# A change to a kernel

A Trainium2 kernel in raw Bass. Each change is traced through the code before it is run; then its result is given, and at the end why.

## The inputs

From the reference program:

~~~python
D_MODEL = 2048
BATCH = 1
SEQ = 256
DEPTH = 1
DEC_BATCH = 8
DEC_SEQ = 4
PAST_LEN = 2048
PAGE_SIZE = 128
MIX_WIDTH = D_MODEL
MLSTM_WIDTH = MIX_WIDTH // 2
MLSTM_HEADS = 4
MLSTM_HEAD_DIM = MLSTM_WIDTH // MLSTM_HEADS
MLSTM_CHUNK = 64
SSM_WIDTH = MIX_WIDTH - MLSTM_WIDTH
SSM_GROUP = 16
SSM_GROUPS = SSM_WIDTH // SSM_GROUP
SSM_STATE = 64
PLE_DIM = 256
PEER_HEADS = 8
PEER_KEYS = 128
PEER_EXPERTS = PEER_KEYS * PEER_KEYS
PEER_TOPK = 16
PEER_KEY_DIM = 128
PEER_BLOCK = 128
EPS = 1e-6
OFF_Q = 0
OFF_K = OFF_Q + MLSTM_WIDTH
OFF_V = OFF_K + MLSTM_WIDTH
OFF_O = OFF_V + MLSTM_WIDTH
OFF_I = OFF_O + MLSTM_WIDTH
OFF_F = OFF_I + MLSTM_HEADS
OFF_U = OFF_F + MLSTM_HEADS
IN_COLS = OFF_U + SSM_WIDTH
kernel_name = 'hymba_mlstm_s5_peer_decode_step'
~~~

The reference program's inputs, by name, type and shape:

~~~text
x_prompt: float32 [1, 256, 2048]
x_sample: float32 [8, 4, 2048]
state_mlstm_C: float32 [1, 8, 4, 256, 256]
state_mlstm_n: float32 [1, 8, 4, 256]
state_mlstm_m: float32 [1, 8, 4]
state_ssm_re: float32 [1, 8, 64, 64]
state_ssm_im: float32 [1, 8, 64, 64]
p_prompt: float32 [1, 1, 256, 256]
p_sample: float32 [1, 8, 4, 256]
norm_mix: float32 [1, 2048]
w_in: float32 [1, 2048, 5128]
b_igate: float32 [1, 4]
b_fgate: float32 [1, 4]
mlstm_norm: float32 [1, 1024]
ssm_A_re: float32 [1, 64, 64]
ssm_A_im: float32 [1, 64, 64]
ssm_B_re: float32 [1, 64, 64, 16]
ssm_B_im: float32 [1, 64, 64, 16]
ssm_C_re: float32 [1, 64, 16, 64]
ssm_C_im: float32 [1, 64, 16, 64]
ssm_D: float32 [1, 64, 16]
ssm_log_dt: float32 [1, 64]
w_glu: float32 [1, 1024, 1024]
b_glu: float32 [1, 1024]
w_out: float32 [1, 2048, 2048]
norm_ffn: float32 [1, 2048]
peer_w_q: float32 [1, 2048, 1024]
peer_keys: float32 [1, 8, 2, 128, 64]
peer_u: float32 [1, 16384, 2048]
peer_v: float32 [1, 16384, 2048]
norm_ple: float32 [1, 2048]
w_ple_gate: float32 [1, 2048, 2048]
w_ple_proj: float32 [1, 256, 2048]
norm_final: float32 [2048]
~~~

## The kernel

This version passes the check below. Parts that the changes do not touch are left out, as marked.

~~~python
from contextlib import ExitStack
import itertools
import math
import concourse.bass as bass
from concourse import mybir
F32 = mybir.dt.float32
F32R = mybir.dt.float32r
U32 = mybir.dt.uint32
ALU = mybir.AluOpType
ACT = mybir.ActivationFunctionType
AX = mybir.AxisListType
P = 128
D = 2048
KD = D // P
TP, NB, NS = 256, 8, 4
# ... lines 16 to 31 left out
O_Z = 2 * NJ * T
# ... lines 33 to 48 left out
    def do(self, ins, sem=None):
        s = self.chain if sem is None else sem
        ins.then_inc(s, 1)
        self.n[s.name] = self.n.get(s.name, 0) + 1
        self.open[s.name] = s
    def settle(self):
        for name, s in self.open.items():
            n = self.n[name]
            if self.per is not None:
                i, per = self.per
                self.eng.wait_ge(s, i * per.get(name, 0) + n)
            else:
                self.eng.wait_ge(s, n)
        self.open = {}
# ... lines 63 to 70 left out
def build(nc, ins, outs):
    ctx = ExitStack()
    with ctx:
        def sb(name, shape, dt=F32):
# ... lines 75 to 80 left out
        def sem(name):
            if name not in sems:
                sems[name] = ctx.enter_context(nc.semaphore(name))
            return sems[name]
# ... lines 85 to 104 left out
        banks = ctx.enter_context(nc.psum_tensor("ps", [P, 4096], F32))
        ps = [banks[:, 512 * i:512 * (i + 1)] for i in range(8)]
# ... lines 107 to 117 left out
        natural = [ring[:, 0, 2048 * s:2048 * s + 2048] for s in range(2)]
        part_h = alias("part_h", ring_at + 16384, 4, 512)
        part_l = alias("part_l", ring_at + 16384 + 8192, 4, 512)
        act_h = alias("act_h", sb_at["gel"], 2, TP)
        act_l = alias("act_l", sb_at["ex3"], 2, TP)
        identr = alias("identr", sb_at["m0"], P)
        def wk(off, *shape):
            n = math.prod(shape)
            ap = work[:, off:off + n]
            if len(shape) == 2:
                ap = ap.rearrange("p (a b) -> p a b", b=shape[1])
            elif len(shape) == 3:
                ap = ap.rearrange("p (a b c) -> p a b c", b=shape[1], c=shape[2])
            return ap
# ... lines 132 to 137 left out
        xin = wk(O_Z, 3, D)
# ... lines 139 to 167 left out
        def dve_squares(v, n, added):
            acc, sq, before = nT[:, 0, :], nT[:, 1, :], n // 2
            def one(i, c, s):
                h = low[:, ds(i * (2 * T) + c * T, T)]
                v.wait_ge(sem(added), i * 2 + (c + 1))
                if isinstance(i, int) and (i, c) == (0, 0):
                    v.tensor_tensor(acc, h, h, ALU.mult).then_inc(sem("acc_done"), 1)
# ... lines 175 to 178 left out
                v.tensor_tensor(acc, acc, sq, ALU.add).then_inc(sem("acc_done"), 1)
# ... lines 180 to 212 left out
        def dve_norm(v, o, n, high=None, lo=None):
            v.wait_ge(sem("ss_done"), n + 1)
            o.do(v.tensor_scalar(rs[:], ps[7][:, 0:T], 1.0 / D, EPS, ALU.mult, ALU.add), sem("ms_ready"))
# ... lines 216 to 231 left out
        def act_norm_high(act, o, n, high, beside=None):
            for k in range(KD):
# ... lines 234 to 236 left out
                o.do(act.copy(high[:, k, :], gel[:, k % 2, :]), sem("n_high"))
# ... lines 238 to 271 left out
        def tile_pair(sp, name, src, i):
            base = TRIPLE[name][0]
            for s in range(2):
# ... lines 275 to 278 left out
                sp.dma_start(natural[s].rearrange("p (k n) -> p k n", n=P), src(i, s)).then_inc(sem(f"nat_in{s}"), 16)
# ... lines 280 to 311 left out
        def high_parts(act, o, name, evac, per, only_first=False, ahead=False):
            base, _ = TRIPLE[name]
            def quarter(i, c, s, head):
                act.wait_ge(sem(f"nat_in{s}"), i * 16 + 16 * ((base + c) // 2 + 1))
                for q in range(4):
# ... lines 317 to 319 left out
                    o.do(act.copy(part_h[:, q, :], natural[s][:, 512 * k:512 * k + 512]), sem("high_done"))
# ... lines 321 to 325 left out
        def low_parts(v, o, name, bank, evac, per, only_first=False, ahead=False):
            base, _ = TRIPLE[name]
            def quarter(i, c, s, head):
                for q in range(4):
                    v.wait_ge(sem("high_done"), i * 8 + (4 * (base + c) + q + 1))
                    k = part_of(name, q)
                    src = natural[s][:, 512 * k:512 * k + 512] if bank is None else bank(q)
# ... lines 333 to 341 left out
        def dve_s5_setup(v, o):
# ... lines 343 to 381 left out
            o.do(v.tensor_tensor(t, fre, fim, ALU.add))
# ... lines 383 to 386 left out
            o.do(v.tensor_scalar(k, are, 1.0, None, ALU.subtract))
# ... lines 388 to 393 left out
            o.do(v.tensor_tensor(fre, fre, c, ALU.add))
            o.do(v.tensor_tensor(fim, fim, k, ALU.subtract))
# ... lines 396 to 400 left out
            o.do(v.tensor_scalar(rows8, ps[5][0:8, 0:T], gb8[:, 0:1], None, ALU.add), sem("gate_copied"))
# ... lines 402 to 410 left out
            for q, op in ((0, ALU.subtract), (1, ALU.add)):
# ... lines 412 to 417 left out
        def cmul_add(v, o, dst, a, src, tmp):
            o.do(v.tensor_tensor(tmp[0], a[0], src[0], ALU.mult))
            o.do(v.tensor_tensor(tmp[1], a[1], src[1], ALU.mult))
            o.do(v.tensor_tensor(tmp[2], a[0], src[1], ALU.mult))
            o.do(v.tensor_tensor(tmp[3], a[1], src[0], ALU.mult))
            o.settle()
            o.do(v.tensor_tensor(dst[0], dst[0], tmp[0], ALU.add))
            o.do(v.tensor_tensor(dst[1], dst[1], tmp[2], ALU.add))
            o.settle()
            o.do(v.tensor_tensor(dst[0], dst[0], tmp[1], ALU.subtract))
            o.do(v.tensor_tensor(dst[1], dst[1], tmp[3], ALU.add))
            o.settle()
        def cmul(v, o, dst, a, src, tmp):
            o.do(v.tensor_tensor(tmp[0], a[0], src[0], ALU.mult))
            o.do(v.tensor_tensor(tmp[1], a[1], src[1], ALU.mult))
            o.do(v.tensor_tensor(tmp[2], a[0], src[1], ALU.mult))
            o.do(v.tensor_tensor(tmp[3], a[1], src[0], ALU.mult))
            o.settle()
            o.do(v.tensor_tensor(dst[0], tmp[0], tmp[1], ALU.subtract))
            o.do(v.tensor_tensor(dst[1], tmp[2], tmp[3], ALU.add))
            o.settle()
        CMUL = 8
        def dve_s5_scan(v, o):
# ... lines 441 to 449 left out
            smp = [s[:, :, TP:T].rearrange("p j (b s) -> p s j b", s=NS) for s in st]
            s0 = [s0T[:, q, :].rearrange("p (b j) -> p j b", j=NJ) for q in range(2)]
            aB = [bc(x, NB) for x in a]
            for s in range(NS):
                src = s0 if s == 0 else [x[:, s - 1] for x in smp]
                cmul_add(v, o, [x[:, s] for x in smp], aB, src, [t[:, :, 0:NB] for t in tS])
            chk = [s[:, :, 0:TP].rearrange("p j (k t) -> p t j k", t=CH) for s in st]
# ... lines 457 to 462 left out
            end = [s[:, :, CH - 1:TP:CH] for s in st]
# ... lines 464 to 479 left out
            for q in range(2):
                o.do(v.tensor_copy(send[:, q, 0, :], st[q][:, :, TP - 1]))
                o.do(v.tensor_copy(send[:, q, 1:1 + NB, :],
                                   st[q][:, :, TP + NS - 1:T:NS].rearrange("p j b -> p b j")))
# ... lines 484 to 510 left out
        def smp4(x):
            return x[:, :, TP:T].rearrange("p h (b s) -> p h b s", s=NS)
# ... lines 513 to 516 left out
        def sp_mlstm(sp):
            sp.wait_ge(sem("sout_ready"), 1)
            for q, (a, b) in enumerate(((5, 10), (6, 11))):
# ... lines 520 to 558 left out
        def pe_mlstm(pe):
# ... lines 560 to 563 left out
            for g in range(12):
                arr, rest = divmod(g, 6)
                i, half = divmod(rest, 2)
# ... lines 567 to 569 left out
                for j in range(4):
                    m = pe.transpose(ps[g % 4][0:n, j * P:(j + 1) * P],
                                     zT[:, 8 + 8 * arr + 4 * half + j, t0:t0 + n], ident[:])
# ... lines 573 to 575 left out
            for q, row in enumerate((rI, r7)):
                for i, (t0, n) in enumerate(TOK):
# ... lines 578 to 584 left out
            def products_with_q(h):
# ... lines 586 to 594 left out
                for c in range(2):
                    m = pe.matmul(ps[0][0:TS, 384:384 + TS], ks[c][:, TP:T], qs[c][:, TP:T], start=(c == 0), stop=(c == 1))
# ... lines 597 to 607 left out
            for h in range(H):
# ... lines 609 to 613 left out
                def both(bank, lhs, before):
# ... lines 615 to 618 left out
                    return pe.matmul(bank[:, TP:T], lhs(2), S[0:TS, 384:416], start=False, stop=True)
                def den_before(bank):
                    for c in range(2):
                        pe.matmul(bank[:, TP:T], ones[:], qn[:, 2 + c, hs, :], start=(c == 0), stop=False)
                both(ps[1], lambda i: ones[0:TOK[i][1], :], den_before).then_inc(sem("den_done"), 1)
                for e in range(2):
                    c0 = h * DH + e * P
                    def num_before(bank):
                        pe.wait_ge(sem("qc_copied"), h + 1)
                        pe.matmul(bank[:, TP:T], nbs[0:TS, e * P:(e + 1) * P], ident[0:TS, 0:TS], start=True, stop=False)
# ... lines 629 to 662 left out
        def act_mlstm(act, o):
            act.wait_ge(sem("n0_done"), 1)
            o.do(act.copy(n0T.rearrange("p a b c -> p (a b c)"), ps[4][:, 0:64]), sem("n0_copied"))
            for g in range(12):
                arr, rest = divmod(g, 6)
                i, half = divmod(rest, 2)
# ... lines 669 to 671 left out
                o.do(act.copy(dst[0:n, i, 512 * half:512 * half + 512], ps[g % 4][0:n, 0:512]), sem("tok_copied"))
            act.wait_ge(sem("m_ready"), 1)
            o.settle()
            o.do(act.activation(r2, r6, ACT.Exp, scale=-1.0))
            o.do(act.activation(w0, w0, ACT.Exp))
            o.do(act.activation(r7, r7, ACT.Exp), sem("wk_ready"))
            def weights_of(h):
                S = S_[h % 2]
                act.wait_ge(sem("sarg_ready"), h + 1)
                o.do(act.activation(S[:, 0:384], S[:, 0:384], ACT.Exp, scale=-1.0))
                o.do(act.activation(S[0:TS, 384:416], S[0:TS, 384:416], ACT.Exp, scale=-1.0), sem("sexp_ready"))
                act.wait_ge(sem("qc_done"), h + 1)
                o.do(act.copy(nbs[0:TS, :], ps[4][0:TS, 0:DH]), sem("qc_copied"))
            weights_of(0)
            for h in range(H):
                act.wait_ge(sem("pc_done"), h + 1)
                o.do(act.copy(pC[:, 2 * h:2 * h + 2, :], ps[4][:, 0:512].rearrange("p (a b) -> p a b", a=2)),
# ... lines 689 to 700 left out
            o.do(act.copy(nrow[0:72, :], ps[5][0:72, 0:P]), sem("nrow_copied"))
        def split_mix(v, o, c0, n, name):
# ... lines 703 to 706 left out
            for c in range(c0, c0 + n):
                o.do(v.tensor_tensor(mix_l[:, c, :], mix[:, c, :], mix_h[:, c, :].bitcast(F32), ALU.subtract), sem(name))
        def dve_gate_rows(v, o):
# ... lines 710 to 714 left out
            o.do(v.scalar_tensor_tensor(flat(rF), flat(rF), 0.0, flat(r2), ALU.min, ALU.subtract))
            o.settle()
            o.do(v.memset(r7[:, :, 0:1], 0.0))
            o.do(v.memset(r7[:, :, TP:T:NS], 0.0))
            o.settle()
            o.do(v.tensor_tensor_scan(flat(r3), flat(r7), flat(rF), 0.0, ALU.mult, ALU.add))
            o.settle()
            o.do(v.tensor_tensor(flat(rI), flat(rI), flat(r3), ALU.subtract))
            o.do(v.tensor_scalar(flat(r7), flat(r7), 1.0, -NEG, ALU.subtract, ALU.mult))
# ... lines 724 to 727 left out
            first = r4[:, :, TP:T:NS]
            o.do(v.tensor_tensor(first, first, m0b.rearrange("p b h -> p h b"), ALU.max))
            o.settle()
            o.do(v.tensor_tensor_scan(flat(r5), flat(r7), flat(r4), 0.0, ALU.add, ALU.max))
            o.settle()
            o.do(v.tensor_tensor(flat(r6), flat(r3), flat(r5), ALU.add))
            w4 = w0.rearrange("p h (b s) -> p h b s", s=NS)
            o.do(v.tensor_tensor(w4, bc(m0b.rearrange("p b h -> p h b"), NS), smp4(r5), ALU.subtract))
            o.do(v.tensor_tensor(r7[:, :, 0:TP], rI[:, :, 0:TP], r5[:, :, TP - 1:TP].to_broadcast([P, H, TP]),
                                 ALU.subtract))
            o.do(v.tensor_tensor(smp4(r7), smp4(rI), smp4(r5)[:, :, :, NS - 1:NS].to_broadcast([P, H, NB, NS]),
                                 ALU.subtract))
            o.settle()
            o.do(v.tensor_copy(mrow[0:1, 0:4], r6[0:1, :, TP - 1]), sem("m_ready"))
            v.wait_ge(sem("bc_done"), 8)
            o.do(v.tensor_copy(mrow[0:1, 4:36].rearrange("p (b h) -> p b h", h=H),
                               r6[0:1, :, TP + NS - 1:T:NS].rearrange("p h b -> p b h")), sem("mrow_ready"))
        def dve_mlstm(v, o):
# ... lines 746 to 761 left out
            def weights_of(h):
# ... lines 763 to 765 left out
                for i, (lo, hi, t0) in enumerate(((0, 256, 0), (256, 384, 128), (384, 416, TP))):
                    n = TOK[i][1]
                    o.do(v.tensor_scalar(S[0:n, lo:hi], r5[0:n, h, t0:t0 + hi - lo], cols[0:n, 4 * i + h:4 * i + h + 1],
                                         0.0, ALU.subtract, ALU.max), sem("sarg_ready") if i == 2 else None)
                qs = zT[:, 2 * h:2 * h + 2, TP:T]
# ... lines 771 to 797 left out
            for h in range(H):
# ... lines 799 to 808 left out
                for b in range(NB):
                    v.wait_ge(sem("cn_done"), NB * h + b + 1)
                    cs = CR[h % 2][:, b].rearrange("p a b -> p (a b)")
                    o.do(v.scalar_tensor_tensor(cs, cs, w0[:, h, NS * b + NS - 1:NS * b + NS],
                                                ps[6 + b % 2][:, 0:512], ALU.mult, ALU.add), sem("cn_read"))
# ... lines 814 to 816 left out
                o.do(v.tensor_tensor(ncol[:, 1:9, h, :], ntmp, ps[5][:, 2:18].rearrange("p (c b) -> p b c", c=2),
                                     ALU.add), sem("nc_read"))
# ... lines 819 to 823 left out
                o.do(v.tensor_scalar(rs[:], ps[1][:, 0:T], 1.0 / DH, EPS, ALU.mult, ALU.add), sem("hms_ready"))
# ... lines 825 to 845 left out
        iF = wk(9832, 2, 2 * TK)
        eq = wk(9896, 2, 2 * TK, TK)
# ... lines 848 to 854 stand in the diff
        e12 = wk(X + NI, 2, NI)
        gt = wk(X + 3 * NI, 1, NI)[:, 0, :]
        val = wk(X + 4 * NI, 1, NI)[:, 0, :]
# ... lines 858 to 862 left out
        ohB = [wk(O_OH + 1024 * s + 512, 4, P) for s in range(2)]
        far = gel[:].rearrange("p a t -> p (a t)")[:, 0:512].rearrange("p (a k) -> p a k", k=P)
# ... lines 865 to 875 stand in the diff
        vh = alias("v_high", ring_at + 16384, 2, 1024)
        vl = alias("v_low", ring_at + 16384 + 8192, 2, 1024)
        otok = wk(19700, 2, D)
        COLS = [slice(0, P), slice(P, 2 * P), slice(2 * P, NI)]
        def sp_peer(sp):
# ... lines 881 to 898 stand in the diff
            def onehots(g, js):
                s, t = g % 2, 4 * g
                if g >= 2:
                    pool.wait_ge(sem("g_done"), g - 1)
                for j in js:
# ... lines 904 to 913 stand in the diff
                if 0 <= k < 64 and k % 2 == 0:
                    onehots(k // 2, range(4))
            pool.wait_ge(sem("ex3_copied"), 8)
# ... lines 917 to 930 stand in the diff
        def pe_peer(pe):
            pe.wait_ge(sem("key_in"), 16)
# ... lines 933 to 953 left out
            def tokens(bank, of):
                for k in range(KD):
# ... lines 956 to 960 left out
                    if k % 4 == 3:
                        m.then_inc(sem("c_done"), 1)
            pe.wait_ge(sem("ffn_copied"), 1)
            pe.wait_ge(sem("scr_copied"), 16)
            tokens(0, lambda k: (ffn_h[:, k, 0:P], ffn_l[:, k, 0:P]))
            pe.wait_ge(sem("ffn_copied"), 4)
            tokens(4, lambda k: (flat(fs_h[:, k]), flat(fs_l[:, k])))
            pe.wait_ge(sem("cs_copied"), 4)
            tokens(4, lambda k: (ffn_h[:, k, P:2 * P], ffn_l[:, k, P:2 * P]))
            def spread(g):
                s = g % 2
                pe.wait_ge(sem("oh_pool"), g + 1)
                if g < 32:
# ... lines 974 to 978 left out
                for j in range(4):
                    m = pe.matmul(ps[2 + s][:, j * P:(j + 1) * P], ohA[s][:, j, :], ohB[s][:, j, :], start=True, stop=True)
# ... lines 981 to 987 stand in the diff
                m.then_inc(sem("ex3_done"), 1)
                for g in range(32 * i, 32 * i + 32):
                    spread(g)
            pe.wait_ge(sem("g_copied"), 64)
            def tile(b, slot, first, last):
                for hf in range(2):
# ... lines 994 to 996 left out
                    for i in range(2):
                        a_h, a_l = (a[:, slot, i * P:(i + 1) * P] for a in (act_h, act_l))
                        for a in (a_h, a_l):
                            for c in range(2):
                                pe.matmul(ps[4 * i + 2 * hf + c], a, vh[:, hf, 512 * c:512 * c + 512],
                                          start=first and a is a_h, stop=False)
                    pe.wait_ge(sem("vl_done"), b * 2 + (hf + 1))
                    for i in range(2):
                        for c in range(2):
                            m = pe.matmul(ps[4 * i + 2 * hf + c], act_h[:, slot, i * P:(i + 1) * P],
# ... lines 1007 to 1010 left out
            with pe.Fori(1, PK // 2 - 1) as i:
                tile(i * 2, 0, False, False)
# ... lines 1013 to 1019 stand in the diff
                pe.wait_ge(sem("o_copied1"), c + 1)
                if k % 4 >= 2:
# ... lines 1022 to 1025 left out
                pe.matmul(bank[:, TP:T], acc[:, k * P:(k + 1) * P], sel, start=True, stop=True).then_inc(sem("turned"), 1)
        def act_peer(act, o):
            def copy_q(i, c, s):
                act.wait_ge(sem("q_used"), i * 8 + 4 * (TRIPLE["wq"][0] + c + 1))
                o.do(act.copy(work[:, ds(i * (2 * T) + c * T, T)], ps[4 + s][:, 0:T]), sem("tile_freed"))
            high_parts(act, o, "wq", copy_q, {"tile_freed": 2}, ahead=True)
            o.do(act.copy(identr, ident[:]), sem("ffn_copied"))
            act.wait_ge(sem("tile_freed"), sum(TRIPLE["wq"]))
            o.do(act.copy(qS, qpT[:, :, TP:T].unsqueeze(2).to_broadcast([P, PH, 4, TS])), sem("ffn_copied"))
            for g in range(2):
                act.wait_ge(sem("key_done"), g + 1)
                o.do(act.copy(keyT[:, 4 * g:4 * g + 4, :], ps[g][:, 0:512].rearrange("p (a b) -> p a b", b=P)),
                     sem("key_copied"))
            for i in range(2):
                for b in range(4):
                    act.wait_ge(sem("scr_done"), 4 * i + b + 1)
                    dst = scr[i].rearrange("p (h c) k -> p h c k", c=2)[:, 4 * (b // 2):4 * (b // 2) + 4, b % 2, :]
                    o.do(act.copy(dst, ps[4 * i + b][:, 0:512].rearrange("p (h k) -> p h k", k=PK)), sem("scr_copied"))
            for b in range(4):
                act.wait_ge(sem("scr_done"), 8 + b + 1)
                for r in range(2):
                    q = 2 * (b // 2) + r
                    dst = scr[2][TS * q:TS * (q + 1)].rearrange("p (h c) k -> p h c k", c=2)[:, :, b % 2, :]
                    o.do(act.copy(dst, ps[b][TS * q:TS * (q + 1), 256 * r:256 * r + 256].rearrange("p (h k) -> p h k", k=PK)),
                         sem("scr_copied"))
            for a, to in ((ffn_h, fs_h), (ffn_l, fs_l)):
                o.do(act.copy(to, a[:, :, TP:T].bitcast(F32).unsqueeze(2).to_broadcast([P, KD, 4, TS])), sem("ffn_copied"))
# ... lines 1053 to 1064 stand in the diff
                o.do(act.mul(nkey[:, COLS[i]], ps[i][:, P:2 * P], -1.0), sem("ex3_copied"))
            def onehots(g):
                s, t = g % 2, 4 * g
# ... lines 1068 to 1070 left out
                o.settle()
                if g >= 2:
                    act.wait_ge(sem("g_done"), g - 1)
# ... lines 1074 to 1083 stand in the diff
            for g in range(32):
                if g < 31:
                    onehots(g + 1)
                copy_gates(g)
            values(1)
            for g in range(32, 64):
                copy_gates(g)
            act.wait_ge(sem("g_copied"), 64)
            o.settle()
# ... lines 1093 to 1105 stand in the diff
                    o.do(act.copy(vh[:, hf, :], natural[b % 2][:, 1024 * hf:1024 * hf + 1024]), sem("vh_done"))
                    if hf == 0 and b + 1 < PK:
                        gates_high(b + 1)
            act.wait_ge(sem("v_done"), 2 * PK)
            for c in range(4):
                o.do(act.copy(otok[:, 0, 512 * c:512 * c + 512], ps[c]), sem("o_copied0"))
        def dve_peer(v, o):
            low_parts(v, o, "wq", None, None, {}, ahead=True)
            rest = iter(range(NG))
            made = [0]
# ... lines 1116 to 1121 stand in the diff
                    o.do(v.tensor_tensor_reduce(rows[k % NR], rows[k % NR], cT[k // P], 1.0, 0.0, ALU.mult, ALU.add,
                                                val[:, k:k + 1]), sem("dot_done"))
            def best16(src, m, vals, places, beside):
                for half in range(2):
                    for a in range(m):
                        o.do(v.max(vals[:, a, 8 * half:8 * half + 8], src[:, a, :]))
                        beside()
                    o.settle()
                    for a in range(m):
                        o.do(v.max_index(places[:, a, 8 * half:8 * half + 8], vals[:, a, 8 * half:8 * half + 8], src[:, a, :]))
                        if half == 0:
                            o.do(v.match_replace(src[:, a, :], vals[:, a, 0:8], src[:, a, :], -3.0e38))
                        beside()
                    o.settle()
            def pick(src, at, beside):
                best16(src, 4, tv, ti, beside)
                o.do(v.tensor_copy(tf, ti))
                t4 = tv.rearrange("p (h c) r -> p h c r", c=2)
                o.do(v.tensor_tensor(cand, bc(t4[:, :, 0, :], TK), t4[:, :, 1:2, :].to_broadcast([P, 2, TK, TK]), ALU.add))
# ... lines 1141 to 1143 left out
                o.do(v.tensor_tensor(gt[:, cs].rearrange("p (h r) -> p h r", r=TK), vs,
                                     vs[:, :, 0:1].to_broadcast([P, 2, TK]), ALU.subtract))
                for c, (op, k) in enumerate(((ALU.logical_shift_right, 4), (ALU.bitwise_and, 15))):
# ... lines 1147 to 1161 left out
                o.do(v.tensor_reduce(e12[:, :, cs], eq, AX.X, ALU.add))
                o.settle()
                o.do(v.scalar_tensor_tensor(idx[:, cs], e12[:, 0, cs], float(PK), e12[:, 1, cs], ALU.mult, ALU.add),
                     sem("idx_ready"))
            def softmax(i):
                cs = COLS[i]
# ... lines 1168 to 1181 stand in the diff
            def every(n):
                def beside():
                    if next(count) % n == n - 1:
                        dots(made[0] + 1)
                return beside
            o.do(v.tensor_reduce(sel, ident[:].rearrange("p (g t) -> p t g", t=TS), AX.X, ALU.add))
            for q in range(4):
                v.wait_ge(sem("scr_copied"), 2 * (q // 2) + 2)
                pick(scr[0][:, 4 * q:4 * q + 4, :], 2 * TK * q, every(3) if q else lambda: None)
# ... lines 1191 to 1198 stand in the diff
                if q == 2:
                    gated(0)
            v.wait_ge(sem("scr_copied"), 16)
            pick(scr[2], 2 * P, every(2))
            dots(NG - 16)
            softmax(1)
            softmax(2)
            dots(NG)
# ... lines 1207 to 1214 left out
                    o.do(v.tensor_scalar(ohA[s][:, j, :], iota[:], ex3[:, 0, t + j:t + j + 1], ex3[:, 2, t + j:t + j + 1],
                                         ALU.is_equal, ALU.mult), sem("oh_dve") if j else None)
# ... lines 1217 to 1234 stand in the diff
                    o.do(v.tensor_tensor(vl[:, hf, :], natural[b % 2][:, 1024 * hf:1024 * hf + 1024],
                                         vh[:, hf, :].bitcast(F32), ALU.subtract), sem("vl_done"))
                if b % 2 == 1 and b // 2 < NS_:
# ... lines 1238 to 1240 left out
                if 74 <= b < 74 + NS_:
# ... lines 1242 to 1245 left out
            for k in range(KD):
                v.wait_ge(sem("turned"), k + 1)
                h = hT[:, k, :]
                o.do(v.tensor_tensor(h, h, ps[k // 4 + 4 * (k % 2)][:, 0:T], ALU.add), sem("pv_added"))
            o.settle()
        proj = wk(0, 2, D)
        pN = wk(4096, 3, PLE)
        pT = wk(4864, 2, T)
        yout = wk(8192, 3, D)
        def sp_tail(sp):
            w = ins["w_ple_gate"][0].rearrange("(k p) n -> p k n", p=P)
            sp.wait_ge(sem("v_done"), 2 * PK)
            for i, (t0, n) in enumerate(TOK):
                src = ins["p_prompt"][0, 0, t0:t0 + n, :] if i < 2 else ins["p_sample"][0].rearrange("b s d -> (b s) d")
                sp.dma_start(pN[0:n, i, :], src).then_inc(sem("p_in"), 16)
            for s in range(2):
                sp.dma_start(natural[s].rearrange("p (k n) -> p k n", n=P), w[:, :, s * P:(s + 1) * P]).then_inc(
                    sem(f"nat_in{s}"), 16)
            sp.dma_start(proj, ins["w_ple_proj"][0].rearrange("(k p) n -> p k n", p=P)).then_inc(sem("proj_in"), 16)
            with sp.Fori(1, KD // 2) as i:
                for s in range(2):
                    sp.wait_ge(sem("low_done"), i * 8 + 4 * (TRIPLE["gate"][0] + s - 1))
                    sp.dma_start(natural[s].rearrange("p (k n) -> p k n", n=P), w[:, :, ds(i * 256 + s * P, P)]).then_inc(
                        sem(f"nat_in{s}"), 16)
            for i, (t0, n) in enumerate(TOK):
# ... lines 1271 to 1275 left out
        def pe_tail(pe):
            pe.wait_ge(sem("p_in"), 48)
            pe.wait_ge(sem("pv_added"), 16)
            for i, (t0, n) in enumerate(TOK):
# ... lines 1280 to 1310 left out
        def act_tail(act, o):
            act.wait_ge(sem("pt_done"), 1)
            for c in range(2):
                o.do(act.copy(pT[:, c, :], ps[c][:, 0:T]), sem("pt_copied") if c else None)
            act.wait_ge(sem("pv_added"), 16)
            act_norm(act, 2, lambda: high_parts(act, o, "gate", None, {}, only_first=True))
            def copy_e(c):
                act.wait_ge(sem("e_done"), c + 1)
                o.do(act.copy(eT[:, c, :], ps[4 + c % 2][:, 0:T]), sem("e_copied"))
# ... lines 1320 to 1327 left out
            for g in range(0, 12, 2):
# ... lines 1329 to 1331 left out
                o.do(act.copy(yout[0:n, i, 512 * q:512 * q + 512], ps[g % 4][0:n, 0:512]), sem("y_out0"))
        def dve_tail(v, o):
# ... lines 1334 to 1337 left out
            def gated(i, c, s):
# ... lines 1339 to 1343 left out
                o.do(v.tensor_tensor(h, h, e, ALU.add), sem("h_added"))
# ... lines 1345 to 1354 left out
        block = ctx.enter_context(nc.Block())
        @block.sync
# ... lines 1357 to 1363 stand in the diff
                               ("mlstm_norm", 8), ("b_glu", 8)):
                a = ins[name] if name == "norm_final" else ins[name][0]
                sp.dma_start(vrow[at:at + rows, :], a.rearrange("(r p) -> r p", p=P)).then_inc(v, 16)
                at += rows
# ... lines 1368 to 1370 left out
            def weights(name, src, c0):
                base, nb, kt = STREAM[name]
                w = src.rearrange("(k p) n -> p k n", p=P)
                first = 0
                if base == 0:
# ... lines 1376 to 1378 left out
                    first = 1
                with sp.Fori(first, nb // 2) as i:
# ... lines 1381 to 1387 left out
            for q, name in enumerate(AB):
                sp.dma_start(r32[0:NJ, q, :], ins[name][0].rearrange("(j g) p -> j (g p)", g=2)).then_inc(s5, 16)
            sp.dma_start(dtr[0:NJ, :], ins["ssm_log_dt"][0].rearrange("(j g) -> j g", g=2)).then_inc(s5, 16)
            for q, name in enumerate(("re", "im")):
# ... lines 1392 to 1438 left out
        def _(pe):
            pe.wait_ge(sem("const_ready"), 1)
            for g in range(12):
# ... lines 1442 to 1448 stand in the diff
                    m = pe.transpose(ps[g % 4][:, j * n:(j + 1) * n],
                                     xin[0:n, i, (4 * q + j) * P:(4 * q + j + 1) * P], ident[0:n, 0:n])
# ... lines 1451 to 1473 left out
            for g in range(8):
                src, q, half = [Bbd, Cbd][g // 4], (g // 2) % 2, g % 2
# ... lines 1476 to 1478 left out
                for j in range(4):
                    u = 4 * half + j
# ... lines 1481 to 1531 left out
        def _(act):
            o_act.eng = act
            o = o_act
            for g in range(0, 12, 2):
# ... lines 1536 to 1538 left out
                o.do(act.copy(hT[:, 4 * q:4 * q + 4, t0:t0 + n],
                              ps[g % 4][:, 0:4 * n].rearrange("p (a b) -> p a b", b=n)), sem("xt_copied0"))
            act.wait_ge(sem("vec_done"), 1)
            o.do(act.copy(gv[:], ps[4][:, 0:88]), sem("vec_copied"))
# ... lines 1543 to 1546 left out
            o.do(act.activation(dtr[0:NJ, :], dtr[0:NJ, :], ACT.Exp), sem("dt_ready"))
            def copy_tiles(name, dst, fn=None):
                base, nb, kt = STREAM[name]
                def one(i, b, peeled=False):
                    act.wait_ge(sem("mm_done"), i * 4 + (2 * base + b + 1))
                    src = ps[b][:, 0:T]
                    d = dst[:, b, :] if peeled else dst[:, ds(i * 4 + b, 1), :]
                    if not peeled:
                        src = src.unsqueeze(1)
                    o.do(act.copy(d, src), sem("mm_freed"))
# ... lines 1557 to 1563 left out
            o.do(act.activation(r32[0:NJ, 4, :], r32[0:NJ, 2, :], ACT.Exp))
# ... lines 1565 to 1568 left out
            o.do(act.copy(s0T, ps[6][:, 0:512].rearrange("p (a b) -> p a b", a=2)), sem("s0_copied"))
            for g in range(8):
                dst = [BT, CT][g // 4][(g // 2) % 2]
                half = g % 2
                act.wait_ge(sem("bct_done"), g + 1)
                o.do(act.copy(dst[:, 4 * half:4 * half + 4, :],
                              ps[4 + g % 4][:, 0:512].rearrange("p (a b) -> p a b", b=P)), sem("bct_copied"))
            for j in range(NJ):
                act.wait_ge(sem("bu_done"), 2 * j + 1)
                o.do(act.copy(st[0][:, j, :], ps[4 + 2 * (j % 2)][:, 0:T]), sem("bu_copied0"))
            copy_tiles("z", zT)
            for u in range(8):
                act.wait_ge(sem("y_sum"), u + 1)
                o.do(act.activation(uT[:, u, :], uT[:, u, :], ACT.Gelu_apprx_tanh), sem("yg_ready"))
            o.settle()
            act.wait_ge(sem("send_done"), 1)
            o.do(act.copy(sout[0:NJ, 0:2, :], ps[6][0:NJ, 0:2 * P].rearrange("p (a b) -> p a b", b=P)))
            o.do(act.copy(sout[:, 2:6, :], ps[7][:, 0:512].rearrange("p (a b) -> p a b", b=P)), sem("sout_ready"))
            for r in range(8):
                act.wait_ge(sem("bc_done"), r + 1)
                o.do(act.copy(exf[:, r, :], ps[4 + r % 4][:, 0:T]), sem("bc_copied"))
# ... lines 1590 to 1592 left out
            o.do(act.activation(r2, r2, ACT.Exp, scale=-1.0))
# ... lines 1594 to 1611 left out
        def _(v):
# ... lines 1613 to 1629 left out
            for u in range(8):
                v.wait_ge(sem("y_done"), u + 1)
                o.do(v.scalar_tensor_tensor(uT[:, u, :], uT[:, u, :], gv[:, 80 + u:81 + u], ps[4 + u % 2][:, 0:T],
                                            ALU.mult, ALU.add), sem("y_sum"))
# ... lines 1634 to 1640 left out
            def add(i, c, s):
                v.wait_ge(sem("q_used"), i * 8 + (4 * c + 4))
                h = low[:, ds(i * (2 * T) + c * T, T)]
                o.do(v.tensor_tensor(h, h, ps[4 + s][:, 0:T], ALU.add), sem("tile_freed"))
                squares(i, c, s)
            low_parts(v, o, "out", None, add, {"tile_freed": 2}, ahead=True)
# ... lines 1647 to 1655 left out
_OUTS = [(1, TP, D), (NB, NS, D),
         (1, 1, H, DH, DH), (1, 1, H, DH), (1, 1, H), (1, 1, G, SP_), (1, 1, G, SP_),
         (1, NB, H, DH, DH), (1, NB, H, DH), (1, NB, H), (1, NB, G, SP_), (1, NB, G, SP_)]
def kernel(**inputs):
# ... lines 1660 to 1664 left out
    for name in _INS:
        a = np.ascontiguousarray(inputs[name])
        arrays[f"in_{name}"] = a
        ins[name] = nc.dram_tensor(f"in_{name}", a.shape, mybir.dt.from_np(a.dtype), kind="ExternalInput").ap()
    outs = [nc.dram_tensor(f"out_{i}", shape, F32, kind="ExternalOutput").ap() for i, shape in enumerate(_OUTS)]
# ... lines 1670 to 1672 left out
~~~

## The check

Each version is built for the chip and then run in the instruction-level simulator with its race detector on. The run must end, and the outputs must be finite and agree with the reference within bounds. A version can fail by a data race, a semaphore race, a deadlock, NaN or inf, wrong values, a read of memory that it has not written, or a refusal by the build. The simulator fills memory that was never written with NaN and refuses most reads of bytes that still belong to an earlier tile.

## Change 1, to the kernel above

~~~diff
--- before.py
+++ after.py
@@ -848,7 +848,7 @@
         fs_h = alias("fs_h", work_at + 4 * 10944, KD, 4, TS)
         fs_l = alias("fs_l", work_at + 4 * 12992, KD, 4, TS)
         qS = wk(15040, PH, 4, TS)
-        dense = wk(0, P, TP)
+        dense = wk(0, 2, P, P)
         X = P * TP
         NI = 2 * P + 2 * TK
         idx = work[:, X:X + NI].bitcast(U32)
@@ -865,11 +865,25 @@
         nkey = rs
         cS = low[:, KD * T:KD * T + D]
         rows = [ring[:, s // 2, 2048 * (s % 2):2048 * (s % 2) + 2048] for s in range(4)] + [low[:, KD * T + D:KD * T + 2 * D]]
+        rows += [wk(27648 + D * i, 1, D)[:, 0, :] for i in range(2)]
         NR = len(rows)
+        ctok = [wk(18000 + D * i, 1, D)[:, 0, :] for i in range(2)]
+        prod = wk(22704, 1, D)[:, 0, :]
         srow = [rows[4], wk(O_OH, 1, D)[:, 0, :]]
         acc = cS
         cT = [banks[:, 0:D], banks[:, D:2 * D]]
         NG = 2 * P
+        def on_pool(k):
+            return k % 4 == 3 and 11 <= k < P + 52
+        by_dve, by_pool = [0], [0]
+        for k in range(NG):
+            by_dve.append(by_dve[-1] + (not on_pool(k)))
+            by_pool.append(by_pool[-1] + on_pool(k))
+        def wait_row_read(e, k):
+            if on_pool(k):
+                e.wait_ge(sem("prod_ready"), by_pool[k + 1])
+            else:
+                e.wait_ge(sem("dot_done"), by_dve[k + 1])
         NS_ = TS
         u_rows, v_rows = ins["peer_u"][0], ins["peer_v"][0]
         v_v = v_rows.rearrange("(a b) d -> a b d", b=PK)
@@ -881,18 +895,18 @@
             sp.wait_ge(sem("q_used"), 4 * KD)
             sp.dma_start(keyn, ins["peer_keys"][0].rearrange("h c k d -> k (h c) d")).then_inc(sem("key_in"), 16)
             for s in range(2):
-                sp.wait_ge(sem("dot_done"), NG - NG % NR + s - (NR if NG % NR <= s else 0) + 1)
-                sp.dma_start(natural[s], v_v[:, s, :]).then_inc(sem(f"v_in{s}"), 16)
+                wait_row_read(sp, NG - 1 - (NG - 1 - s) % NR)
+                sp.dma_start(natural[s], v_v[:, s, :]).then_inc(sem(f"nat_row_in{s}"), 16)
             with sp.Fori(1, PK // 2) as i:
                 for s in range(2):
                     sp.wait_ge(sem("vl_done"), i * 4 + (2 * s - 2))
                     sp.dma_start(natural[s], v_v[:, ds(i * 2 + s, 1), :].rearrange("a b d -> a (b d)")).then_inc(
-                        sem(f"v_in{s}"), 16)
+                        sem(f"nat_row_in{s}"), 16)
         def pool_peer(pool):
             def gather(n):
                 pool.wait_ge(sem("idx_ready"), n // 32 + 1)
                 if n >= NR:
-                    pool.wait_ge(sem("dot_done"), n - NR + 1)
+                    wait_row_read(pool, n - NR)
                 pool.indirect_dma_start(rows[n % NR], None, u_rows,
                                         bass.IndirectOffsetOnAxis(ap=idx[:, n:n + 1], axis=0)).then_inc(
                     sem(f"g_in{n % NR}"), 16)
@@ -904,10 +918,21 @@
                     m = pool.tensor_scalar(ohA[s][:, j, :], iota[:], ex3[:, 0, t + j:t + j + 1], ex3[:, 2, t + j:t + j + 1],
                                            ALU.is_equal, ALU.mult)
                 m.then_inc(sem("oh_pool"), 1)
+            def products(k):
+                if k < 0 or not on_pool(k):
+                    return
+                pool.wait_ge(sem(f"g_in{k % NR}"), 16 * (k // NR + 1))
+                if by_pool[k] == 0:
+                    pool.wait_ge(sem("cs_copied"), 12)
+                else:
+                    pool.wait_ge(sem("pool_sum"), by_pool[k])
+                pool.tensor_tensor(prod, rows[k % NR], ctok[k // P], ALU.mult).then_inc(sem("prod_ready"), 1)
             for n in range(P):
                 gather(n)
+                products(n - 4)
             for n in range(P, NG):
                 gather(n)
+                products(n - 4)
                 k = n - P - 52
                 if k == 0:
                     pool.wait_ge(sem("ex3_copied"), 4)
@@ -917,14 +942,12 @@
             for g in range(32, 64):
                 onehots(g, (2, 3))
             pool.wait_ge(sem("g_done"), 64)
-            pool.wait_ge(sem("dot_done"), NG)
+            pool.wait_ge(sem("dot_done"), by_dve[NG])
             pool.wait_ge(sem("idx_ready"), 9)
-            for half, (table, done) in enumerate(((u_rows, "s_dot"), (v_rows, "s_added"))):
+            for half, table in enumerate((u_rows, v_rows)):
                 for j in range(NS_):
-                    if j >= 2:
-                        pool.wait_ge(sem(done), j - 1)
-                    elif half:
-                        pool.wait_ge(sem("s_dot"), NS_ - 1 + j)
+                    if half or j >= 2:
+                        pool.wait_ge(sem("s_used"), NS_ * half + j - 1)
                     pool.indirect_dma_start(srow[j % 2], None, table,
                                             bass.IndirectOffsetOnAxis(ap=idx[:, NG + j:NG + j + 1], axis=0)).then_inc(
                         sem(f"s_in{j % 2}"), 16)
@@ -981,7 +1004,7 @@
                 m.then_inc(sem("g_done"), 1)
             for i in range(2):
                 pe.wait_ge(sem("val_ready"), i + 1)
-                pe.wait_ge(sem("dot_done"), P * (i + 1))
+                pe.wait_ge(sem("dot_done"), by_dve[P * (i + 1)])
                 for q in range(3):
                     a = e12[:, q, COLS[i]] if q < 2 else val[:, COLS[i]]
                     m = pe.transpose(ps[i][:, q * P:(q + 1) * P], a, ident[:])
@@ -1013,7 +1036,7 @@
                 tile(i * 2 + 1, 1, False, False)
             tile(PK - 2, 0, False, False)
             tile(PK - 1, 1, False, True)
-            pe.wait_ge(sem("s_added"), NS_)
+            pe.wait_ge(sem("s_used"), 2 * NS_)
             for k in range(KD):
                 c = k // 4
                 pe.wait_ge(sem("o_copied0"), c + 1)
@@ -1053,12 +1076,22 @@
             for b in range(4):
                 act.wait_ge(sem("c_done"), 4 + b + 1)
                 o.do(act.copy(cS[:, 512 * b:512 * b + 512], ps[4 + b]), sem("cs_copied"))
+            act.wait_ge(sem("c_done"), 12)
+            for i in range(2):
+                for b in range(4):
+                    o.do(act.copy(ctok[i][:, 512 * b:512 * b + 512], ps[4 * i + b]), sem("cs_copied"))
+            def sums(first, upto):
+                for k in range(first, upto):
+                    if on_pool(k):
+                        act.wait_ge(sem("prod_ready"), by_pool[k + 1])
+                        o.do(act.activation(prod, prod, ACT.Copy, accum_out=val[:, k:k + 1]), sem("pool_sum"))
             def softmax_exp(i, groups):
                 act.wait_ge(sem("idx_ready"), groups)
-                o.do(act.activation(gt[:, COLS[i]], gt[:, COLS[i]], ACT.Exp), sem("vexp_ready"))
+                o.do(act.activation(gt[:, COLS[i]], gt[:, COLS[i]], ACT.Exp), sem("act_gates"))
             def values(i):
-                act.wait_ge(sem("dot_done"), P * (i + 1))
-                o.do(act.activation(val[:, COLS[i]], val[:, COLS[i]], ACT.Gelu_apprx_tanh), sem("gelu_done"))
+                act.wait_ge(sem("dot_done"), by_dve[P * (i + 1)])
+                o.settle()
+                o.do(act.activation(val[:, COLS[i]], val[:, COLS[i]], ACT.Gelu_apprx_tanh), sem("act_gates"))
                 act.wait_ge(sem("ex3_done"), i + 1)
                 for q in range(3):
                     o.do(act.copy(ex3[:, q, COLS[i]], ps[i][:, q * P:(q + 1) * P]), sem("ex3_copied"))
@@ -1074,10 +1107,13 @@
                 o.do(act.activation(ohB[s], far, ACT.Relu, scale=-1.0, bias=1.0), sem("oh_act"))
             def copy_gates(g):
                 act.wait_ge(sem("g_done"), g + 1)
-                o.do(act.copy(dense[:, :, 4 * g:4 * g + 4], ps[2 + g % 2].rearrange("p (t k) -> p k t", k=P)),
+                o.do(act.copy(dense[:, g // 32, :, 4 * (g % 32):4 * (g % 32) + 4], ps[2 + g % 2].rearrange("p (t k) -> p k t", k=P)),
                      sem("g_copied"))
+            sums(0, 64)
             softmax_exp(0, 4)
+            sums(64, P)
             values(0)
+            sums(P, NG)
             softmax_exp(1, 8)
             softmax_exp(2, 9)
             onehots(0)
@@ -1093,13 +1129,13 @@
             def gates_high(b):
                 if b >= 2:
                     act.wait_ge(sem("v_done"), 2 * b - 2)
-                o.do(act.copy(act_h[:, b % 2, :], dense[:, b, :]), sem("ah_done"))
+                o.do(act.copy(act_h[:, b % 2, :].rearrange("p (i t) -> p i t", t=P), dense[:, :, b, :]), sem("ah_done"))
             gates_high(0)
             for b in range(PK):
                 if b == 70:
-                    act.wait_ge(sem("s_dot"), NS_)
-                    o.do(act.activation(val[:, COLS[2]], val[:, COLS[2]], ACT.Gelu_apprx_tanh), sem("gelu_done"))
-                act.wait_ge(sem(f"v_in{b % 2}"), 16 * (b // 2 + 1))
+                    act.wait_ge(sem("s_used"), NS_)
+                    o.do(act.activation(val[:, COLS[2]], val[:, COLS[2]], ACT.Gelu_apprx_tanh), sem("act_gates"))
+                act.wait_ge(sem(f"nat_row_in{b % 2}"), 16 * (b // 2 + 2))
                 for hf in range(2):
                     if b >= 1:
                         act.wait_ge(sem("v_done"), 2 * b + hf - 1)
@@ -1116,6 +1152,8 @@
             def dots(upto):
                 for k in itertools.islice(rest, max(0, upto - made[0])):
                     made[0] += 1
+                    if on_pool(k):
+                        continue
                     v.wait_ge(sem(f"g_in{k % NR}"), 16 * (k // NR + 1))
                     if k % P == 0:
                         v.wait_ge(sem("c_done"), 4 + 8 * (k // P))
@@ -1168,14 +1206,14 @@
                 m = (cs.stop - cs.start) // TK
                 g = gt[:, cs].rearrange("p (h r) -> p h r", r=TK)
                 at = slice(PH * i, PH * i + m)
-                v.wait_ge(sem("vexp_ready"), i + 1)
+                v.wait_ge(sem("act_gates"), (1, 3, 4)[i])
                 o.do(v.tensor_reduce(gsum[:, 0, at], g, AX.X, ALU.add))
                 o.settle()
                 o.do(v.reciprocal(gsum[:, 1, at], gsum[:, 0, at]))
                 o.settle()
                 o.do(v.tensor_tensor(g, g, bc(gsum[:, 1, at], TK), ALU.mult))
             def gated(i):
-                v.wait_ge(sem("gelu_done"), i + 1)
+                v.wait_ge(sem("act_gates"), (2, 5, 6)[i])
                 o.settle()
                 o.do(v.tensor_tensor(val[:, COLS[i]], val[:, COLS[i]], gt[:, COLS[i]], ALU.mult), sem("val_ready"))
             count = itertools.count()
@@ -1191,8 +1229,8 @@
             v.wait_ge(sem("scr_copied"), 8)
             for q in range(2):
                 pick(scr[1][:, 4 * q:4 * q + 4, :], P + 2 * TK * q, every(1))
+            dots(P)
             softmax(0)
-            dots(P)
             for q in range(2, 4):
                 dots(made[0] + 4)
                 pick(scr[1][:, 4 * q:4 * q + 4, :], P + 2 * TK * q, every(2))
@@ -1217,18 +1255,19 @@
             def sample_dot(j):
                 v.wait_ge(sem(f"s_in{j % 2}"), 16 * (j // 2 + 1))
                 o.do(v.tensor_tensor_reduce(srow[j % 2], srow[j % 2], cS, 1.0, 0.0, ALU.mult, ALU.add,
-                                            val[:, NG + j:NG + j + 1]), sem("s_dot"))
+                                            val[:, NG + j:NG + j + 1]), sem("s_used"))
             def sample_add(j):
                 v.wait_ge(sem(f"s_in{j % 2}"), 16 * (NS_ // 2 + j // 2 + 1))
                 a = val[:, NG + j:NG + j + 1]
                 o.settle()
                 if j == 0:
-                    o.do(v.tensor_scalar(acc, srow[0], a, None, ALU.mult), sem("s_added"))
+                    o.do(v.tensor_scalar(acc, srow[0], a, None, ALU.mult), sem("s_used"))
                 else:
-                    o.do(v.scalar_tensor_tensor(acc, srow[j % 2], a, acc, ALU.mult, ALU.add), sem("s_added"))
+                    o.do(v.scalar_tensor_tensor(acc, srow[j % 2], a, acc, ALU.mult, ALU.add), sem("s_used"))
             for b in range(PK):
                 v.wait_ge(sem("ah_done"), b + 1)
-                o.do(v.tensor_tensor(act_l[:, b % 2, :], dense[:, b, :], act_h[:, b % 2, :].bitcast(F32), ALU.subtract),
+                o.do(v.tensor_tensor(act_l[:, b % 2, :].rearrange("p (i t) -> p i t", t=P), dense[:, :, b, :],
+                                     act_h[:, b % 2, :].bitcast(F32).rearrange("p (i t) -> p i t", t=P), ALU.subtract),
                      sem("al_done"))
                 for hf in range(2):
                     v.wait_ge(sem("vh_done"), 2 * b + hf + 1)
@@ -1357,7 +1396,7 @@
         def _(sp):
             for i, (t0, n) in enumerate(TOK):
                 src = ins["x_prompt"][0, t0:t0 + n, :] if i < 2 else ins["x_sample"].rearrange("b s d -> (b s) d")
-                sp.dma_start(xin[0:n, i, :], src).then_inc(sem(f"x_in{i}"), 16)
+                sp.dma_start(xin[0:n, i, :], src).then_inc(sem(f"nat_row_in{i}"), 16)
             v = sem("vec_in")
             at = 0
             for name, rows in (("norm_mix", 16), ("norm_ffn", 16), ("norm_ple", 16), ("norm_final", 16),
@@ -1442,7 +1481,7 @@
                 i, q = divmod(g, 4)
                 n = TOK[i][1]
                 if q == 0:
-                    pe.wait_ge(sem(f"x_in{i}"), 16)
+                    pe.wait_ge(sem(f"nat_row_in{i}"), 16)
                 if g >= 4:
                     pe.wait_ge(sem(f"xt_copied{g % 2}"), (g - 4) // 2 + 1)
                 for j in range(4):
~~~

### Trace

1. Hunks in order:
- `dense` becomes `[2, P, P]`, still words 0..32767 of `work`.
- `rows` gains two slots (words 27648..31743), so NR is 7. New: `ctok` (18000..22095), `prod` (22704..24751), `on_pool`, `by_dve`, `by_pool`, `wait_row_read`.
- SP: `v_in*` becomes `nat_row_in*`, with new waits for the first value rows.
- Pool: the gather wait, `products`, and `s_used` replacing `s_dot`/`s_added`.
- PE: `dot_done` and `s_used` counts.
- ACT: eight copies from banks 0..7 to `ctok`, `sums`, `act_gates`, a new index for `dense`.
- DVE: skipped dots, `act_gates` counts, `dots(P)` before `softmax(0)`, `s_used`, a new view of `dense`.
- Start: `x_in*` becomes `nat_row_in*`.

2. Counts. `on_pool(k)` holds for k = 11, 15, ..., 179, which is 43 rows. `by_pool[128]` is 30 (11..127), `by_pool[131]` is 30 and `by_pool[135]` is 31. For SP, s=0 gives 255 - 255%7 = 252 (slot 0) and s=1 gives 255 - 254%7 = 253 (slot 1). Neither is a Pool row, so both waits are on `dot_done` and name the last reader of their slot. Closed.

3. Does the new `dense` overwrite live rows? `copy_gates(g)` for g < 32 writes half 0, words 0..16383. `ctok`, `prod` and slots 5 and 6 lie in half 1. Half 1 is written from g = 32, after `values(1)`, which waits `dot_done` at `by_dve[256]`; ACT's own `sums(P, NG)` has consumed every product by then. Closed by `dense[:, g // 32, ...]` and that wait. What occupied words 18000..31743 before is defined in lines left out. The visible guards are `c_done` 12 before `ctok` and `cs_copied` 12 before the first `prod`.

4. Merged semaphores. ACT raises `act_gates` in the order exp 0, gelu 0, exp 1, exp 2, gelu 1, gelu 2. DVE waits 1, 3, 4 for softmax and 2, 5, 6 for `gated`, which agree. `s_used`: half 1, j=0 waits 31, which is the dot of j=30, the last reader of `srow[0]`; j=1 waits 32. PE waits 64. `nat_row_in0` starts with 16 for x, so the value tile b=0 is 32, matching `b // 2 + 2`. All close.

5. PSUM. ACT now reads banks 0..3 after `c_done` 12. DVE's dots read `cT[0]`, the same banks, once `c_done` is 4. Does anything order them? Dot 0 waits only `g_in0` and `c_done` 4, so nothing does. Both are reads. The Trainium skill (PSUM) says that reads by two engines of one bank and quadrant collide too. The overlap depends on whether PE finishes its last token products while DVE is in early dots, and on whether the simulator counts two reads. Possible, not certain.

6. Product loop, first trips. Pool does `gather(n)` then `products(n - 4)`. At n=15, k=11: it waits `g_in4` at 32 (11//7 = 1) and `cs_copied` 12. ACT has made 4 + 8 copies, so this is met. At k=15 it waits `pool_sum` 1, which ACT raises in `sums(0, 64)`. Gather 18 waits `prod_ready` 1 for row 11, already issued. Closed.

7. Middle trips. ACT stops at `softmax_exp(0, 4)` until `idx_ready` 4. Pool can still do product 67 (needs 14 sums, through k=63); product 71 waits for ACT. DVE takes only 26 rows before the end of the fourth pick (three picks, 26 `beside` calls each, `every(3)`), so it never needs those rows and `idx_ready` 4 arrives. Then `sums(64, P)` runs, `dots(P)` completes, and `softmax(0)` finds `act_gates` 1. Closed.

8. Trips around k = 128. ACT's order is `sums(64, P)`, `values(0)`, `sums(P, NG)`. `values(0)` raises `act_gates` to 2 and then executes `act.wait_ge(sem("ex3_done"), i + 1)`. PE raises `ex3_done` to 1 only after `val_ready` 1, which DVE's `gated(0)` raises. So ACT makes no sum for k >= 128 before `gated(0)`.

9. How far does Pool get meanwhile? n=135: product 131 waits `pool_sum` 30, already met by the sum of 127. n=139: `gather(139)` is issued, then `products(135)` waits `pool_sum` at `by_pool[135]` = 31. The 31st sum is that of k=131, inside `sums(P, NG)`. Pool stops there, and gather 140 is not issued.

10. Does DVE reach `gated(0)` without row 140? After `dots(P)`, `made` is 128. At q=2 `dots(made[0] + 4)` takes it to 132. Rows 128..131 need gathers up to 131 only. Then `pick(scr[1]..., every(2))`: `best16(src, 4, ...)` calls `beside` 2 * (4 + 4) = 16 times, giving 8 dots, k = 132..139 (135 and 139 are skipped). `made` is 140. The candidates still need their 16 best, over `cand` with two heads. That call stands in lines 1141 to 1143, left out, but `best16` has `beside` as a required parameter and `pick` holds only that one. With m=2 it gives 8 more calls and 4 more rows, k = 140..143 (143 is skipped).

11. Dot 140: 140 % 4 is 0, so it belongs to DVE, which waits `g_in0` at 16 * 21. Gather 140 sits behind product 135 in Pool's program. The cycle is: DVE at dot 140 waits for Pool; Pool at product 135 waits for ACT's sum of 131; ACT waits `ex3_done` 1; PE waits `val_ready` 1; DVE would raise that in `gated(0)`, after the pick. Could slot waits soften it? Gather 139 waits row 132, already dotted, so Pool does reach product 135. No timing changes this, since every edge is program order or a count. Before the change Pool had no wait on ACT here, so dots up to 143 could proceed.

12. Remaining places. `gates_high` and `act_l` use matching `(i t)` views of 256 elements. `activation` with Copy in place over `prod` raises `pool_sum` before Pool overwrites it. `o.settle()` in `values` covers the accumulated columns. All close.

13. Ranking. The hang of step 11 holds on every schedule, with one link, the `beside` of the second `best16`, read from a signature rather than from a printed call. The bank collision of step 5 would come earlier in time, but needs overlap and a simulator that flags two reads. The forecast is a deadlock in the third pick of `scr[1]`'s loop at q=2, with DVE, Pool, ACT and PE waiting in a ring.

Verdict before the run: it deadlocks (chance of passing: 13 in 100).

### Result

The version failed with a data race.

~~~text
PsumBankConflict: PSUM bank conflict (core 0): DVE READ(ps) and the earlier Activation READ(ps) both use PSUM bank 0, partitions 0-31, and nothing orders them: the earlier instruction is Activation instruction #318 and engine DVE is only synchronized with Activation instructions through #311.
Prior Instruction I-6083 : ACT TensorCopy wait:S[c_done]>=12 out=[dt.float32@work_set+18000:[[36864, 128], [1, 512]]] in=[dt.float32@ps_set:[[4096, 128], [1, 512]]]  update:S[cs_copied]++1
Current Instruction I-8911 : DVE TENSOR_TENSOR_REDUCE wait:S[c_done]>=4 out=[dt.float32@ring_set:[[8192, 128], [1, 2048]], dt.float32@work_set+33920:[[36864, 128], [1, 1]]] in=[dt.float32@ring_set:[[8192, 128], [1, 2048]], dt.float32@ps_set:[[4096, 128], [1, 2048]], 0, 1] isa_opcode=174 verify=True op_name=TENSOR_TENSOR_REDUCE rd1_en=True subdim=0 shape=CustomDveShape.TTSS imm2=0.0 row=1 perf_max=0 stateful=False 
~~~

## Trying a fix

Step 5 found it: DVE's dot I-8911, released by `c_done` 4, reads bank 0 unordered with ACT's `ctok` copy I-6083 at `c_done` 12. DVE needs `cs_copied` 8. Step 11's hidden ring, likely real, needs ACT to take sums 131 and 135 before `values(0)`.

~~~diff
--- before.py
+++ after.py
@@ -1112,7 +1112,7 @@
             sums(0, 64)
             softmax_exp(0, 4)
-            sums(64, P)
+            sums(64, P + 8)
             values(0)
-            sums(P, NG)
+            sums(P + 8, NG)
             softmax_exp(1, 8)
             softmax_exp(2, 9)
@@ -1158,4 +1158,5 @@
                     if k % P == 0:
                         v.wait_ge(sem("c_done"), 4 + 8 * (k // P))
+                        v.wait_ge(sem("cs_copied"), 8 + 4 * (k // P))
                     o.do(v.tensor_tensor_reduce(rows[k % NR], rows[k % NR], cT[k // P], 1.0, 0.0, ALU.mult, ALU.add,
                                                 val[:, k:k + 1]), sem("dot_done"))
~~~

At 8, `cs_copied` covers the `cS` copies and banks 0..3; at 12 it covers banks 4..7. No copy depends on a dot. Product 135 needs gather 139, hence dot 132, which DVE makes before `gated(0)`, so the earlier sums close no ring. They let gathers reach 147, past the rows that DVE takes before `gated(0)`. The remaining risk is an overlap of `ctok`, `prod` or the new rows with left-out buffers. Chance of passing: 77 in 100.

The patched version passed the check.

The run confirms that the three edits together pass; none was tested alone, so the `sums` split is not proven necessary, nor was this run on a chip. The `cs_copied` wait cures the race. It gives up dots on DVE before the third token product and ACT's four `ctok[0]` copies. At dot 128 it adds no new order, because `softmax(0)` already waits for a later ACT increment. That the ring closes still rests on a left-out `best16` call.

## Why change 1 failed

The deciding rule is in the message and in the Trainium skill's PSUM page: two engines that access one bank and quadrant at once collide, two reads included, with status 1004 and mostly wrong data. A chip run would be harmed whenever the reads overlap (not run).

Before the change, DVE was the only reader of the token products in banks 0 to 3. ACT's earlier `scr` reads there were ordered before `c_done` 4, because PE waits `scr_copied` 16 before its first `tokens` call. The `cS` copies touch banks 4 to 7.

The trace in hindsight. Step 5 found the pair, then discounted it: "The overlap depends on whether PE finishes its last token products while DVE is in early dots". The message faults the missing order, whatever the overlap. The doubt about two reads is settled by the message, which reports a read against a read; the PSUM page, which step 5 cites, includes reads against reads too. Step 13 then ranked the hang first, although dot 0 comes well before dot 140 in DVE's program. The absence of order was as certain as the cycle.

Of the 26 rows that DVE takes by the end of the fourth pick (step 7), 0 to 25, rows 11, 15, 19 and 23 are Pool rows, so DVE makes 22 dots. Step 7 also has ACT stop at `idx_ready` 4 while Pool goes on to product 67. ACT reaches that wait only after product 63, which follows gather 67 in Pool's program and so needs dot 60. DVE makes dot 60 only after the fourth pick, when `idx_ready` is already 4 (counting the left-out `best16` call as in step 10). Its conclusion is unaffected.

The hang of steps 8 to 11 was never seen in a run, since the race ended the first one. Its printed links hold, and it remains likely. The patched version takes the sums of 131 and 135 before `values(0)`, so it does not have this ring. Moving all of `sums(P, NG)` ahead of `values(0)` would close another: Pool waits `ex3_copied` 4 at n = 180, and product 179 comes only at n = 183.

To carry over. When a change adds a second engine's read of the same PSUM bank and quadrant, look for a semaphore path between the two readers. The PSUM page counts read against read as a collision, and this checker reports the missing order itself, so it should be ranked by its place in the program.
